# A change to a kernel

A Trainium2 kernel in Tile for eight cores. Each change is traced through the code before it is run; then its result is given, and at the end why.

## The inputs

From the reference program:

~~~python
D_MODEL = 1024
BATCH = 1
SEQ = 512
DEPTH = 2
N_A_LAYERS = DEPTH // 2
N_B_LAYERS = DEPTH - N_A_LAYERS
HEAD_DIM = 64
A_HEADS = D_MODEL // HEAD_DIM
A_WIDTH = A_HEADS * HEAD_DIM
B_WINDOWS = (128, 512, 2048)
B_DILATIONS = (1, 4, 16)
B_GROUPS = len(B_DILATIONS)
B_HEADS_PER_GROUP = D_MODEL // (2 * HEAD_DIM)
B_HEADS = B_GROUPS * B_HEADS_PER_GROUP
B_WIDTH = B_HEADS * HEAD_DIM
B_OUT_WIDTH = B_HEADS_PER_GROUP * HEAD_DIM
BLOCK = 128
NUM_BUCKETS = 32
MAX_DISTANCE = 2048
N_GROUPS = 4
EXPERTS_PER_GROUP = 4
N_EXPERTS = N_GROUPS * EXPERTS_PER_GROUP
TOP_K = 2
D_EXPERT = D_MODEL // 2
EPS = 1e-6
NEG = -1e30
SCALE = HEAD_DIM ** -0.5
kernel_name = "fox_dilated_yoco_hmoe"
_drawn_inputs = setup_float32
def setup_float32(seed: int = 0) -> dict:
    key = jax.random.key(0)
    ks = jax.random.split(key, 24)
    f32 = jnp.float32
    def nrm(k, shape, scale):
        return scale * jax.random.normal(k, shape, f32)
    def gain(k, shape):
        return 1.0 + 0.05 * jax.random.normal(k, shape, f32)
    res = (2 * DEPTH) ** -0.5
    return {
        "x": jax.random.normal(ks[0], (BATCH, SEQ, D_MODEL), f32),
        "a_norm": gain(ks[1], (N_A_LAYERS, D_MODEL)),
        "a_w_in": nrm(ks[2], (N_A_LAYERS, D_MODEL, 3 * A_WIDTH + A_HEADS), D_MODEL ** -0.5),
        "a_b_f": 2.0 + 0.5 * jax.random.normal(ks[3], (N_A_LAYERS, A_HEADS), f32),
        "a_q_gain": gain(ks[4], (N_A_LAYERS, HEAD_DIM)),
        "a_k_gain": gain(ks[5], (N_A_LAYERS, HEAD_DIM)),
        "a_w_out": nrm(ks[6], (N_A_LAYERS, A_WIDTH, D_MODEL), A_WIDTH ** -0.5 * res),
        "kv_norm": gain(ks[7], (D_MODEL,)),
        "kv_w": nrm(ks[8], (D_MODEL, 2 * B_WIDTH), D_MODEL ** -0.5),
        "kv_k_gain": gain(ks[9], (HEAD_DIM,)),
        "rel_bias": nrm(ks[10], (NUM_BUCKETS, B_HEADS), 0.5),
        "b_norm": gain(ks[11], (N_B_LAYERS, D_MODEL)),
        "b_w_q": nrm(ks[12], (N_B_LAYERS, D_MODEL, B_WIDTH), D_MODEL ** -0.5),
        "b_q_gain": gain(ks[13], (N_B_LAYERS, HEAD_DIM)),
        "b_w_out": nrm(ks[14], (N_B_LAYERS, B_OUT_WIDTH, D_MODEL), B_OUT_WIDTH ** -0.5 * res),
        "ffn_norm": gain(ks[15], (DEPTH, D_MODEL)),
        "moe_w_group": nrm(ks[16], (DEPTH, D_MODEL, N_GROUPS), D_MODEL ** -0.5),
        "moe_b_group": nrm(ks[17], (DEPTH, N_GROUPS), 0.01),
        "moe_w_expert": nrm(ks[18], (DEPTH, D_MODEL, N_EXPERTS), D_MODEL ** -0.5),
        "moe_b_expert": nrm(ks[19], (DEPTH, N_EXPERTS), 0.01),
        "moe_w_gate": nrm(ks[20], (DEPTH, N_EXPERTS, D_MODEL, D_EXPERT), D_MODEL ** -0.5),
        "moe_w_up": nrm(ks[21], (DEPTH, N_EXPERTS, D_MODEL, D_EXPERT), D_MODEL ** -0.5),
        "moe_w_down": nrm(ks[22], (DEPTH, N_EXPERTS, D_EXPERT, D_MODEL), D_EXPERT ** -0.5 * res),
    }
def setup_float32(seed=0):
    import zlib
    import numpy as np
    out = dict(_drawn_inputs(seed))
    spreads = {}
    factors = {'a_q_gain': 4.479,
     'a_k_gain': 3.84,
     'kv_norm': 6.537,
     'kv_k_gain': 8.0,
     'b_norm': 7.496,
     'b_q_gain': 8.0,
     'moe_b_group': 6.325,
     'moe_b_expert': 7.592}
    for name, (base, spread) in spreads.items():
        noise = np.random.default_rng([zlib.crc32(name.encode()), seed]).standard_normal(out[name].shape)
        drawn = base * np.exp(spread * noise) if base else spread * noise
        out[name] = __import__('jax').numpy.asarray(drawn.astype(out[name].dtype))
    for name, factor in factors.items():
        out[name] = (out[name] * factor).astype(out[name].dtype)
    return out
def setup_inputs():
    return {k: jnp.asarray(v).astype(jnp.bfloat16) for k, v in setup_float32(0).items()}
~~~

## The kernel

This version passes the check below. Parts that the changes do not touch are left out, as marked.

~~~python
import math
from contextlib import ExitStack
import numpy as np
import ml_dtypes
from concourse import mybir, bass
from concourse.kernels.custom_comms.mesh import tile_mesh_einops_device
F32 = mybir.dt.float32
F16 = mybir.dt.float16
BF = mybir.dt.bfloat16
ACT = mybir.ActivationFunctionType
OP = mybir.AluOpType
AX = mybir.AxisListType
G8 = [list(range(8))]
S = 512
D = 1024
EPS = 1e-6
NEG = -1e30
CAP = 96
BROW = {"0q": (0, 384, 0, False), "0k": (384, 384, 0, True), "1q": (768, 256, 1, False),
        "1k": (1024, 256, 1, True), "2q": (1280, 256, 2, False), "2k": (1536, 256, 2, True)}
BL = 1792
def input_shard_spec():
    e8 = (None, ("core_a", "core_b", "hbm"), None, None)
    return {"moe_w_gate": e8, "moe_w_up": e8, "moe_w_down": e8}
def _bucket(dist):
    d = np.maximum(dist, 16).astype(np.float32)
    large = 16 + (np.log(d / np.float32(16)) / np.float32(math.log(2048 / 16)) * np.float32(16)).astype(np.int32)
    large = np.minimum(large, 31)
    return np.where(dist < 16, dist, large)
def _consts():
# ... lines 31 to 39 left out
    cb = np.concatenate([blk, mask, mask.T, tri, ones], axis=1).astype(bf)
    iota = np.tile(r[None, :].astype(np.float32), (128, 1))
    oh = np.zeros((33, BL), np.float32)
    def rows(o, n, g, delta):
        step = (1, 4, 4)[g]
        ok = (delta >= 0) & ((delta <= 128) if g < 2 else (delta % 4 == 0))
        bk = np.where(ok, _bucket(np.maximum(delta, 0) * step), 32)
        oh[bk, o + np.arange(n)] = 1.0
    for name, (o, n, g, up) in BROW.items():
        m = np.arange(n)
        rows(o, n, g, m - 127 if up else n - 129 - m if g == 0 else 127 - m)
    qr = np.tile(np.array([-64.0, -1.0, 0.0])[:, None], (1, 2 * S)).astype(np.float16)
    return dict(idb=idn.astype(bf), idh=idn.astype(np.float16), cb=cb, iota=iota.astype(np.float16), oh=oh.astype(bf),
                cf=np.concatenate([tri_in, pair], axis=1), qr=qr)
def kernel(tc, ins, outs):
    nc = tc.nc
    pid = nc.partition_id()
    cd = {k: nc.inline_tensor(a, name="k_" + k) for k, a in _consts().items()}
    x_d = ins["x"][0]
    SYNC = mybir.DependencyInfo(mybir.DependencyClass.Sync, mybir.DependencyReason.DATA)
    def after(d, *ups):
        for u in ups:
            tc.add_manual_dep(d.ins, u.ins.name, SYNC, reason="pace")
        return d
    with ExitStack() as es:
        sb = es.enter_context(tc.sbuf_pool(name="sb", bufs=1))
        wk = es.enter_context(tc.sbuf_pool(name="wk", bufs=2))
        ps = es.enter_context(tc.psum_pool(name="ps", bufs=1))
        dr = es.enter_context(tc.tile_pool(name="dr", bufs=1, space=bass.MemoryType.DRAM))
        def mmt(shape, dt=F32, name="mm"):
            return ps.tile(shape, dt, tag="mm", bufs=5, name=name)
        def tpt(shape, dt, name="tp"):
            return ps.tile(shape, dt, tag="tp", bufs=2, name=name)
        def act_t(shape, dt=F32, name="ac"):
            return ps.tile(shape, dt, tag="ac", bufs=1, name=name)
        V, A, T, P_, SP = nc.vector, nc.scalar, nc.tensor, nc.gpsimd, nc.sync
        ET = mybir.EngineType
        inorder = {ET.PE, ET.Activation, ET.DVE}
        A.preload_act_table_set("natural_log_exp_and_others")
        xt = sb.tile([128, 4, D], BF, tag="p8", name="xt")
        for t in range(4):
            SP.dma_start(out=xt[:, t], in_=x_d[t * 128:(t + 1) * 128, :])
        anb = sb.tile([128, D], BF, name="anb")
        A.dma_start(out=anb[:], in_=ins["a_norm"][0].partition_broadcast(128))
        identt = sb.tile([128, 128], F16, name="identt")
        ident = identt[:]
        A.dma_start(out=identt[:], in_=cd["idh"][:, :])
        wa = sb.tile([128, 8, 386], BF, name="wa")
        win = ins["a_w_in"][0].rearrange("(k p) e -> p k e", p=128)
        SP.dma_start(out=wa[:, :, 384:386], in_=win[:, :, bass.ds(pid * 2 + 3072, 2)])
        for j in (2, 1, 0):
            SP.dma_start(out=wa[:, :, j * 128:(j + 1) * 128], in_=win[:, :, bass.ds(pid * 128 + j * 1024, 128)])
        idbt = sb.tile([128, 128], BF, name="idbt")
        identb = idbt[:]
        A.dma_start(out=idbt[:], in_=cd["idb"][:, :])
        nrm = sb.tile([20, 128], BF, name="nrm")
        cb = sb.tile([128, 640], BF, name="cb")
        cf = sb.tile([128, 256], F32, name="cf")
        def bcast(src, n, name):
            t = sb.tile([128, n], BF, name=name)
            P_.dma_start(out=t[:], in_=src.partition_broadcast(128))
            return t
        bfb = bcast(ins["a_b_f"][0, bass.ds(pid * 2, 2)], 2, "bfb")
        for i, src in enumerate((ins["a_q_gain"][0], ins["a_k_gain"][0], ins["b_q_gain"][0], ins["kv_k_gain"][:])):
            A.dma_start(out=nrm[16 + i:17 + i, :].rearrange("o (a d) -> o a d", a=2), in_=src.unsqueeze(0).unsqueeze(0).to_broadcast([1, 2, 64]))
        A.dma_start(out=nrm[0:8, :], in_=ins["kv_norm"][:].rearrange("(k p) -> k p", p=128))
        A.dma_start(out=nrm[8:16, :], in_=ins["b_norm"][0].rearrange("(k p) -> k p", p=128))
        A.dma_start(out=cb[:], in_=cd["cb"][:, :])
        A.dma_start(out=cf[:], in_=cd["cf"][:, :])
        blkb, maskb, maskT, trib, onesb = (cb[:, i * 128:(i + 1) * 128] for i in range(5))
        tri_f, pair = cf[:, 0:128], cf[:, 128:256]
        qa = sb.tile([67, 2, S], F16, name="qa")
        ka = sb.tile([67, 2, S], F16, name="ka")
        A.dma_start(out=qa[64:67].rearrange("p h s -> p (h s)"), in_=cd["qr"][:, :])
        iotat = sb.tile([128, 128], F16, name="iotat")
        iota = iotat[:]
        P_.dma_start(out=iotat[:], in_=cd["iota"][:, :])
        rel = sb.tile([33, 3], BF, name="rel")
        P_.memset(rel[32:33, :], NEG)
        P_.dma_start(out=rel[0:32, :].unsqueeze(2), in_=ins["rel_bias"].rearrange("b (g h) -> b g h", g=3)[:, :, bass.ds(pid, 1)])
        oh = sb.tile([33, BL], BF, tag="hB", name="oh")
        P_.dma_start(out=oh[:], in_=cd["oh"][:, :])
        xloc = sb.tile([128, 512], BF, name="xloc")
# ... lines 123 to 125 left out
        for l in range(2):
            t = sb.tile([128, 512], BF, name=f"fng{l}")
# ... lines 128 to 130 left out
            t = sb.tile([64, 20], BF, name=f"rb{l}")
# ... lines 132 to 134 left out
            t = sb.tile([128, 8, 20], BF, name=f"wr{l}")
            wr.append(t)
        def load_wr(l):
            SP.dma_start(out=wr[l][:, :, 0:4], in_=ins["moe_w_group"][l].rearrange("(k p) e -> p k e", p=128))
            SP.dma_start(out=wr[l][:, :, 4:20], in_=ins["moe_w_expert"][l].rearrange("(k p) e -> p k e", p=128))
        load_wr(0)
        wao = sb.tile([128, 8, D], BF, tag="r16", name="wao")
        SP.dma_start(out=wao[:], in_=ins["a_w_out"][0].rearrange("(k p) e -> p k e", p=128))
        W = {}
        def load_w(l, nm, e, *ups):
            src = ins["moe_w_" + nm]
            n = 4 if nm == "down" else 8
            t = sb.tile([128, n, D if nm == "down" else 512], BF, tag=f"w_{nm}{e}", name=f"w_{nm}{l}{e}")
            after(SP.dma_start(out=t[:], in_=src[l, e].rearrange("(k p) f -> p k f", p=128)), *ups)
            W[l, nm, e] = t
        load_w(0, "gate", 0)
        load_w(0, "up", 0)
        load_w(0, "gate", 1)
        load_w(0, "up", 1)
        epsb = sb.tile([128, 1], F32, name="epsb")
        P_.memset(epsb[:], EPS)
        ones64 = sb.tile([128, 64], F16, name="ones64")
        P_.memset(ones64[:], 1.0)
        onesf = sb.tile([128, 128], F32, name="onesf")
        P_.memset(onesf[:], 1.0)
        cumx = sb.tile([128, 4, 2, 3], F16, name="cumx")
        P_.memset(cumx[:], 1.0)
        nmx = sb.tile([128, 4, 2, 3], F16, name="nmx")
        P_.memset(nmx[:], -1.0)
        P_.memset(nmx[:, :, :, 0:1], -64.0)
        def lnexp_rsqrt(out, in_, scale, tmp):
            A.activation(tmp, in_, ACT.Ln, bias=epsb[0:in_.shape[0], :], scale=scale)
            A.activation(out, tmp, ACT.Exp, scale=-0.5)
        oT = sb.tile([128, 8, 64], F16, name="oT")
        ng = sb.tile([128, 20], F32, name="ng")
        xT = sb.tile([128, 8, S], F16, tag="x8", name="xT")
        ssx = sb.tile([128, 4], F32, name="ssx")
        rx = sb.tile([128, 4], F32, name="rx")
        v = sb.tile([128, 4, 128], F16, name="v")
        def norm_rows(pp, half, name):
            cs = slice(half * 256, half * 256 + 256)
            sq = wk.tile([128, 256], BF, tag="sq", name=name + "sq")
            A.activation(sq[:], pp[:, cs], ACT.Square)
            ssp = mmt([128, 256], F32, name + "ss")
            T.matmul(ssp[:], blkb, sq[:], start=True, stop=True)
            rk = wk.tile([128, 256], F32, tag="rk", name=name + "rk")
            lnexp_rsqrt(rk[:], ssp[:], 1.0 / 64, rk[:])
            return rk
        with tc.manual_schedule(engines=inorder):
            pv = mmt([128, 4, 128], F32, "pv")
            fp = act_t([128, 4, 2], F32, "fp")
            xns = []
            for t in range(4):
                junk = wk.tile([128, D], BF, tag="junk", bufs=1, name="junk")
                if t % 2:
                    V.scalar_tensor_tensor(junk[:], xt[:, t], 1.0, xt[:, t], OP.mult, OP.mult, accum_out=ssx[:, t:t + 1])
                else:
                    A.activation(junk[:], xt[:, t], ACT.Square, accum_out=ssx[:, t:t + 1])
                lnexp_rsqrt(rx[:, t:t + 1], ssx[:, t:t + 1], 1.0 / D, rx[:, t:t + 1])
                xn = wk.tile([128, D], F16, tag="xn16", name="xn16")
                V.scalar_tensor_tensor(xn[:], xt[:, t], rx[:, t:t + 1], anb[:], OP.mult, OP.mult)
                tp = tpt([128, 8, 128], F16, "xtp")
                for k in range(8):
                    T.transpose(tp[:, k], xn[:, k * 128:(k + 1) * 128], ident)
                A.copy(xT[:, :, t * 128:(t + 1) * 128], tp[:])
# ... lines 200 to 204 left out
            zf = sb.tile([128, 4, 2], F32, name="zf")
            V.tensor_tensor(zf[:], fp[:], bfb[:].unsqueeze(1).to_broadcast([128, 4, 2]), OP.add)
            zflat = zf[:].rearrange("p t h -> p (t h)")
            za = sb.tile([128, 8], F32, name="za")
            V.scalar_tensor_tensor(za[:], zflat, -1.0, zflat, OP.mult, OP.min)
            ze = sb.tile([128, 8], F32, name="ze")
            A.activation(ze[:], za[:], ACT.Exp)
            A.activation(ze[:], ze[:], ACT.Ln, bias=1.0)
            lf = sb.tile([128, 4, 2], F32, name="lf")
            V.scalar_tensor_tensor(lf[:].rearrange("p t h -> p (t h)"), zflat, 0.0, ze[:], OP.min, OP.subtract)
            A.copy(v[:], pv[:])
# ... lines 216 to 218 left out
            cp = act_t([128, 4, 2], F32, "cp")
# ... lines 220 to 224 left out
            rks = [norm_rows(pk, 0, "k0")]
            for k in range(8):
                T.matmul(pq[:], wa[:, k, 0:128], xT[:, k], start=(k == 0), stop=(k == 7))
                if k == 2:
                    rks.append(norm_rows(pk, 1, "k1"))
# ... lines 230 to 233 left out
            for half in range(2):
                cs = slice(half * 256, half * 256 + 256)
                for h in range(2):
                    hp = slice(h * 64, (h + 1) * 64)
                    V.tensor_tensor(ka[0:64, h, cs], pk[hp, cs], rks[half][hp, :], OP.mult)
            A.copy(ka[64:67], kc[:])
            ng_ps = act_t([128, 20], BF, "ng_ps")
            T.transpose(ng_ps[:], nrm[:], identb[0:20, 0:20])
            V.tensor_copy(ng[:], ng_ps[:])
            gq = sb.tile([128, 2], F32, name="gq")
            V.scalar_tensor_tensor(gq[:, 0:1], ng[:, 16:17], 0.125, ng[:, 17:18], OP.mult, OP.mult)
            V.scalar_tensor_tensor(gq[:, 1:2], ng[:, 18:19], 0.125, ng[:, 19:20], OP.mult, OP.mult)
            rqs = [norm_rows(pq, half, f"q{half}") for half in range(2)]
            for half in range(2):
                cs = slice(half * 256, half * 256 + 256)
                for h in range(2):
                    hp = slice(h * 64, (h + 1) * 64)
                    V.scalar_tensor_tensor(qa[0:64, h, cs], pq[hp, cs], gq[hp, 0:1], rqs[half][hp, :], OP.mult, OP.mult)
            pTs = {}
            def s_max(t):
                N = (t + 1) * 128
                ts = slice(t * 128, N)
                for h in range(2):
                    sc = mmt([128, N], F32, "sc")
                    T.matmul(sc[:], qa[0:66, h, ts], ka[0:66, h, 0:N], start=True, stop=False)
                    T.matmul(sc[:, ts], ident, maskb, start=False, stop=True)
                    V.tensor_reduce(nmx[:, t, h, 2:3], sc[:], AX.X, OP.max, negate=True)
            def s_row(t):
                nt = tpt([3, 2, 128], F16, "nt")
                for h in range(2):
                    T.transpose(nt[:, h], nmx[:, t, h], ident)
                V.tensor_copy(qa[64:67, :, t * 128:(t + 1) * 128], nt[:])
            def s_exp(t):
                ts = slice(t * 128, (t + 1) * 128)
                for h in range(2):
                    st = mmt([128, t + 1, 128], F32, "st")
                    for b in range(t + 1):
                        T.matmul(st[:, b], ka[:, h, b * 128:(b + 1) * 128], qa[:, h, ts], start=True, stop=(b < t))
                    T.matmul(st[:, t], ident, maskT, start=False, stop=True)
                    pT = wk.tile([128, 4, 128], F16, tag=f"pT{h}", name="pT")
                    A.activation(pT[:, 0:t + 1], st[:], ACT.Exp)
                    pTs[t, h] = pT
            def s_pv(t):
                po = mmt([128, 2, 128], F32, "po")
                for o in range(2):
                    for b in range(t + 1):
                        for h in range(2):
                            hp = slice(h * 64, (h + 1) * 64)
                            T.matmul(po[hp, o], ones64[:] if o else v[:, b, hp], pTs[t, h][:, b], start=(b == 0), stop=(b == t))
                rd = wk.tile([128, 128], F32, name="rd")
                V.reciprocal(rd[:], po[:, 1])
                V.tensor_tensor(oT[:, 2 * t:2 * t + 2, :].rearrange("p a b -> p (a b)"), po[:, 0], rd[:], OP.mult)
            s_max(0)
            s_max(1)
            s_row(0)
            s_exp(0)
            s_max(2)
            s_row(1)
            s_exp(1)
            s_pv(0)
            s_max(3)
            s_row(2)
            s_exp(2)
            s_pv(1)
            s_row(3)
            s_exp(3)
            s_pv(2)
            s_pv(3)
        def gather(out, in_, pat, **kw):
            tile_mesh_einops_device(tc, out, in_, repeat=pat, replica_groups=G8, **kw)
        def a2a(out, in_, pat, **kw):
            tile_mesh_einops_device(tc, out, in_, rearrange=pat, replica_groups=G8, **kw)
        oR = sb.tile([128, 8, 64], F16, name="oR")
        a2a(oR[:], oT[:], "R p S f -> S p R f")
        brow = sb.tile([128, BL], BF, tag="hA", name="brow")
        bias = {}
        def build_bias():
            relb = sb.tile([33, 3, 128], BF, name="relb")
            V.tensor_copy(relb[:], rel[:].unsqueeze(2).to_broadcast([33, 3, 128]))
            for g, (o, n) in enumerate(((0, 768), (768, 512), (1280, 512))):
                for i, c0 in enumerate(range(o, o + n, n // 2)):
                    pp = mmt([128, n // 2], F32, "bb")
                    T.matmul(pp[:], relb[:, g], oh[:, c0:c0 + n // 2], start=True, stop=True)
                    (V.tensor_copy if i else A.copy)(brow[:, c0:c0 + n // 2], pp[:])
            bscr = dr.tile([128, BL], BF, name="bscr")
            SP.dma_start(out=bscr[:], in_=brow[:])
            bs = bscr[:]
            for nm, (o, n, g, up) in BROW.items():
                t = sb.tile([128, n - 128], BF, name="bias" + nm)
                SP.dma_start(out=t[:], in_=bass.AP(bs.tensor, bs.offset + o + 127, [[BL - 1, 128], [1, n - 128]]))
                bias[nm] = t
        def out_proj(lhs, w, n, res, h):
            pp = mmt([128, 512], F32, "opj")
            first = None
            for r in range(8):
                for hf in range(2):
                    i = T.matmul(pp[hf * 64:(hf + 1) * 64, :], lhs[:, r], w[:, r, hf * 512:(hf + 1) * 512], start=(r == 0), stop=(r == 7))
                    first = first or i
            V.tensor_tensor(h[:], res[:], pp[:], OP.add)
            return first
        def rstd_of(h):
            ss = wk.tile([128, 1], F32, name="ss")
            junk = wk.tile([128, D], BF, tag="junk", bufs=1, name="junk2")
            A.activation(junk[:, 0:512], h[:], ACT.Square, accum_out=ss[:])
            sp = act_t([128, 1], F32, "ssp")
            T.matmul(sp[:], pair, ss[:], start=True, stop=True)
            rs = wk.tile([128, 1], F32, name="rs")
            lnexp_rsqrt(rs[:], sp[:], 1.0 / D, rs[:])
            return rs
        h1 = sb.tile([128, 512], F32, name="h1")
        first_op = out_proj(oR, wao, 8, xloc, h1)
        def moe(l, h, hout):
            marks = {}
            u = sb.tile([128, 512], F16, tag="t_u", name=f"u{l}")
# ... lines 348 to 352 left out
            uT = sb.tile([128, 4, 128], F16, tag="t_uT", name=f"uT{l}")
# ... lines 354 to 357 left out
            xn = sb.tile([128, 512], F16, tag="t_xn", name=f"xn{l}")
            V.scalar_tensor_tensor(xn[:], h[:], rs[:], fng[l][:], OP.mult, OP.mult)
            xg = sb.tile([128, 8, 512], F16, tag="x8", name=f"xg{l}")
            gather(xg[:], xn[:], "R (q p) c -> S (R p) q c", sizes={"q": 8})
            L = wk.tile([64, 20], F32, name="L")
            V.scalar_tensor_tensor(L[:], lp[:], rs[0:64, :], rbias[l][:], OP.mult, OP.add)
            ngm = wk.tile([64, 1], F32, name="ngm")
            V.tensor_reduce(ngm[:], L[:, 0:4], AX.X, OP.max, negate=True)
            eg = wk.tile([64, 4], F32, name="eg")
            gs = wk.tile([64, 1], F32, name="gs")
            A.activation(eg[:], L[:, 0:4], ACT.Exp, bias=ngm[:], accum_out=gs[:])
            gm = wk.tile([64, 4], F32, name="gm")
            V.tensor_scalar(gm[:], L[:, 0:4], ngm[:], 0.0, OP.add, OP.is_lt)
            el = wk.tile([64, 4, 4], F32, name="el")
            V.scalar_tensor_tensor(el[:], gm[:].unsqueeze(2).to_broadcast([64, 4, 4]), NEG, L[:, 4:20].rearrange("p (g e) -> p g e", g=4), OP.mult, OP.add)
            m8 = wk.tile([64, 8], F32, name="m8")
            elf = el[:].rearrange("p g e -> p (g e)")
            V.max(m8[:], elf)
            nm1 = wk.tile([64, 1], F32, name="nm1")
            V.tensor_scalar(nm1[:], m8[:, 0:1], -1.0, None, OP.mult)
            ee = wk.tile([64, 16], F32, name="ee")
            A.activation(ee[:], elf, ACT.Exp, bias=nm1[:])
            gu = wk.tile([64, 16], F32, name="gu")
            dn = wk.tile([64, 1], F32, name="dn")
# ... lines 382 to 384 left out
            Gt = sb.tile([64, 16], F32, tag="t_Gt", name=f"Gt{l}")
            V.tensor_scalar(Gt[:], gu[:], dn[:], None, OP.mult)
            Ga = sb.tile([128, 4, 16], F32, tag="t_Ga", name=f"Ga{l}")
            gather(Ga[:], Gt[:], "R (t p) c -> S (R p) t c", sizes={"t": 4})
            m = sb.tile([128, 4, 2], BF, tag="t_m", name=f"m{l}")
            marks["g"] = V.tensor_scalar(m[:], Ga[:, :, bass.ds(pid * 2, 2)], 0.0, None, OP.is_gt)
            g16 = sb.tile([128, 4, 2], F16, tag="t_g16", name=f"g16{l}")
# ... lines 392 to 396 left out
            pm = sb.tile([128, 4, 2], F32, tag="t_pm", name=f"pm{l}")
            V.tensor_scalar(pm[:], m[:], -1000.0, 1000.0, OP.mult, OP.add)
            V.tensor_tensor(pm[:], pm[:], pos[:], OP.add)
            P = sb.tile([128, 4, 2, CAP], F16, tag="t_P", name=f"P{l}")
# ... lines 401 to 403 left out
            xs = sb.tile([128, 8, 2 * CAP], F16, tag="t_xs", name=f"xs{l}")
# ... lines 405 to 412 left out
            PT = sb.tile([CAP, 2, S], F16, tag="t_PT", name=f"PT{l}")
            gsl = sb.tile([CAP, 2], F32, tag="t_gsl", name=f"gsl{l}")
            for e in range(2):
# ... lines 416 to 421 left out
                sg = wk.tile([128, 4, CAP], F32, name="sg")
                A.activation(sg[:], pg[:], ACT.Silu)
                hid = wk.tile([128, 4, CAP], BF, name="hid")
# ... lines 425 to 434 left out
            y = sb.tile([CAP, 2, D], BF, tag="t_y", name=f"y{l}")
            A.preload_act_table_set("natural_log_exp_and_others")
# ... lines 437 to 445 left out
            part = sb.tile([128, 8, 512], BF, tag="p8", name=f"part{l}")
            rc = sb.tile([128, 8, 512], BF, tag="r8", name=f"rc{l}")
# ... lines 448 to 465 left out
        h2 = sb.tile([128, 512], F32, name="h2")
        wkv = sb.tile([128, 8, 576], BF, name="wkv")
        wbo = sb.tile([64, 8, D], BF, tag="r16", name="wbo")
        load_w(0, "down", 0, first_op)
# ... lines 470 to 477 left out
        wkf = wkv[:].bitcast(F16)
        for k in range(8):
            for o, n in ((0, 3), (64, 3), (384, 3)):
                c = 8 + k if o == 0 else k
# ... lines 482 to 486 left out
        after(SP.dma_start(out=wbo[:], in_=ins["b_w_out"][0].rearrange("(k p) e -> p k e", p=64)), mk["g"])
        load_wr(1)
        qc = sb.tile([65, 3, S], F16, name="qc")
        kc2 = sb.tile([65, 3, S], F16, name="kc2")
        P_.memset(kc2[64:65], 1.0)
        v0 = sb.tile([128, 4, 128], F16, name="v0")
        v12 = sb.tile([128, 4, 2, 128], F16, name="v12")
        P_.memset(v0[:], 1.0)
        P_.memset(v12[:], 1.0)
        mT = sb.tile([64, 8, 64], F16, name="mT")
        nm0 = sb.tile([128, 4], F16, name="nm0")
        nm12 = sb.tile([128, 2, 4], F16, name="nm12")
        rs = rstd_of(h2)
        hs16 = sb.tile([128, 512], F16, name="hs16")
        V.tensor_scalar(hs16[:], h2[:], rs[:], None, OP.mult)
        tp = tpt([128, 4, 128], F16, "hstp")
        for k in range(4):
            T.transpose(tp[:, k], hs16[:, k * 128:(k + 1) * 128], ident)
        hsT = sb.tile([128, 2, 4, 64], F16, name="hsT")
        V.tensor_copy(hsT[:], tp[:].rearrange("p k (h f) -> p h k f", h=2))
        xall = sb.tile([128, 8, 512], F16, tag="x8", name="xall")
        gather(xall[:], hsT[:].rearrange("p h k f -> p (h k) f"), "R p k f -> S p k (R f)")
        cmark = {}
        def perm(ap):
            return ap.rearrange("p (j r) -> p r j", r=4)
        with tc.manual_schedule(engines=inorder):
            pqks = {}
            def projC(g):
                pp = mmt([128, S], F32, "pqk")
                for k in range(8):
                    rhs = xall[:, k] if g == 0 else perm(xall[:, k])
                    cmark[g] = T.matmul(pp[:], wkf[:, k, g * 128:(g + 1) * 128], rhs, start=(k == 0), stop=(k == 7))
                pqks[g] = pp
            def normC(g):
                pp = pqks[g]
                for half in range(2):
                    cs = slice(half * 256, half * 256 + 256)
                    rk = norm_rows(pp, half, f"c{half}")
                    V.scalar_tensor_tensor(qc[0:64, g, cs], pp[0:64, cs], gq[0:64, 1:2], rk[0:64, :], OP.mult, OP.mult)
                    V.tensor_tensor(kc2[0:64, g, cs], pp[64:128, cs], rk[64:128, :], OP.mult)
            def s12(g):
                sc = mmt([128, 4, 128], F32, "sc12")
                for r in range(4):
                    rs_ = slice(r * 128, (r + 1) * 128)
                    T.matmul(sc[:, r], qc[0:64, g, rs_], kc2[0:64, g, rs_], start=(r == 0), stop=False)
                T.matmul(sc[:], ident, bias[f"{g}q"][:].unsqueeze(1).to_broadcast([128, 4, 128]), start=False, stop=True)
                V.tensor_reduce(nm12[:, g - 1, :], sc[:], AX.X, OP.max, negate=True)
            def s0():
                for ts in ((0, 1), (2, 3)):
                    sc = mmt([128, 2, 256], F32, "sc0")
                    for t in ts:
                        o = 0 if t else 128
                        T.matmul(sc[:, t % 2, o:256], qc[0:64, 0, t * 128:(t + 1) * 128], kc2[0:64, 0, max(t - 1, 0) * 128:(t + 1) * 128], start=(t % 2 == 0), stop=False)
                        T.matmul(sc[:, t % 2, o:256], ident, bias["0q"][:, o:256], start=False, stop=(t % 2 == 1))
                    if ts[0] == 0:
                        V.tensor_reduce(nm0[:, 0:1], sc[:, 0, 128:256], AX.X, OP.max, negate=True)
                        V.tensor_reduce(nm0[:, 1:2], sc[:, 1], AX.X, OP.max, negate=True)
                    else:
                        V.tensor_reduce(nm0[:, 2:4], sc[:], AX.X, OP.max, negate=True)
            projC(1)
            projC(2)
            normC(1)
            projC(0)
            normC(2)
            s12(1)
            pv0 = act_t([128, 4, 64], F32, "pv0")
            for t in range(4):
                for k in range(8):
                    T.matmul(pv0[:, t], xall[:, k, t * 128:(t + 1) * 128], wkf[:, k, 384:448], start=(k == 0), stop=(k == 7))
            normC(0)
            s12(2)
            A.copy(v0[:, :, 0:64], pv0[:])
            pv12 = act_t([128, 4, 128], F32, "pv12")
            for r in range(2):
                for k in range(8):
                    T.matmul(pv12[:, r], perm(xall[:, k])[:, r], wkf[:, k, 448:576], start=(k == 0), stop=(k == 7))
            s0()
            V.tensor_tensor(nm12[:, 0], nm12[:, 0], nm12[:, 1], OP.min)
            for r in range(2, 4):
                for k in range(8):
                    T.matmul(pv12[:, r], perm(xall[:, k])[:, r], wkf[:, k, 448:576], start=(k == 0), stop=(k == 7))
# ... lines 568 to 573 left out
            r12 = sb.tile([1, S], F16, name="r12")
# ... lines 575 to 580 left out
            for g in (1, 2):
# ... lines 582 to 586 left out
                ex[g] = wk.tile([128, 4, 128], F16, tag="ex12", name="ex12")
                A.activation(ex[g][:], st[:], ACT.Exp)
            for b0 in (0, 2):
# ... lines 590 to 594 left out
                e = wk.tile([128, 512], F16, tag="ex0", name="ex0")
# ... lines 596 to 604 left out
            rd = sb.tile([64, S], F32, name="rdc")
            V.reciprocal(rd[:], po[64:128, :])
# ... lines 607 to 610 left out
        mR = sb.tile([64, 8, 64], F16, name="mR")
        a2a(mR[:], mT[:], "R p S f -> S p R f")
        h3 = sb.tile([128, 512], F32, name="h3")
        out_proj(mR, wbo, 8, h2, h3)
        h4 = sb.tile([128, 512], BF, name="h4")
        moe(1, h3, h4)
        fin = sb.tile([128, 8, 512], BF, name="fin")
# ... lines 618 to 623 left out
~~~

## The check

Each version is built for the chip and then run in the instruction-level simulator with its race detector on. The run must end, and the outputs must be finite and agree with the reference within bounds. A version can fail by a data race, a semaphore race, a deadlock, NaN or inf, wrong values, a read of memory that it has not written, or a refusal by the build. The simulator fills memory that was never written with NaN and refuses most reads of bytes that still belong to an earlier tile. Tile gives a tile its slot at its first write; tiles of one tag take their slots in the order in which the code first writes them, while other ready work may be reordered; a deadlock over slots is found when the kernel is built.

## Change 1, to the kernel above

~~~diff
--- before.py
+++ after.py
@@ -77,40 +77,52 @@
         inorder = {ET.PE, ET.Activation, ET.DVE}
         A.preload_act_table_set("natural_log_exp_and_others")
         xt = sb.tile([128, 4, D], BF, tag="p8", name="xt")
+        nrm = sb.tile([28, 128], BF, name="nrm")
+        idbt = sb.tile([128, 128], BF, name="idbt")
+        identb = idbt[:]
+        SP.dma_start(out=idbt[:], in_=cd["idb"][:, :])
+        SP.dma_start(out=nrm[0:8, :], in_=ins["a_norm"][0].rearrange("(k p) -> k p", p=128))
         for t in range(4):
             SP.dma_start(out=xt[:, t], in_=x_d[t * 128:(t + 1) * 128, :])
-        anb = sb.tile([128, D], BF, name="anb")
-        A.dma_start(out=anb[:], in_=ins["a_norm"][0].partition_broadcast(128))
-        identt = sb.tile([128, 128], F16, name="identt")
-        ident = identt[:]
-        A.dma_start(out=identt[:], in_=cd["idh"][:, :])
         wa = sb.tile([128, 8, 386], BF, name="wa")
         win = ins["a_w_in"][0].rearrange("(k p) e -> p k e", p=128)
+        cb = sb.tile([128, 640], BF, name="cb")
+        cf = sb.tile([128, 256], F32, name="cf")
         SP.dma_start(out=wa[:, :, 384:386], in_=win[:, :, bass.ds(pid * 2 + 3072, 2)])
         for j in (2, 1, 0):
             SP.dma_start(out=wa[:, :, j * 128:(j + 1) * 128], in_=win[:, :, bass.ds(pid * 128 + j * 1024, 128)])
-        idbt = sb.tile([128, 128], BF, name="idbt")
-        identb = idbt[:]
-        A.dma_start(out=idbt[:], in_=cd["idb"][:, :])
-        nrm = sb.tile([20, 128], BF, name="nrm")
-        cb = sb.tile([128, 640], BF, name="cb")
-        cf = sb.tile([128, 256], F32, name="cf")
+            if j == 2:
+                SP.dma_start(out=cf[:], in_=cd["cf"][:, :])
+            if j == 1:
+                SP.dma_start(out=cb[:], in_=cd["cb"][:, :])
+        identt = sb.tile([128, 128], F16, name="identt")
+        ident = identt[:]
+        SP.dma_start(out=identt[:], in_=cd["idh"][:, :])
         def bcast(src, n, name):
             t = sb.tile([128, n], BF, name=name)
             P_.dma_start(out=t[:], in_=src.partition_broadcast(128))
             return t
+        epsb = sb.tile([128, 1], F32, name="epsb")
+        P_.memset(epsb[:], EPS)
+        onesf = sb.tile([128, 128], F32, name="onesf")
+        P_.memset(onesf[:], 1.0)
         bfb = bcast(ins["a_b_f"][0, bass.ds(pid * 2, 2)], 2, "bfb")
+        ones64 = sb.tile([128, 64], F16, name="ones64")
+        P_.memset(ones64[:], 1.0)
+        cumx = sb.tile([128, 4, 2, 3], F16, name="cumx")
+        P_.memset(cumx[:], 1.0)
+        nmx = sb.tile([128, 4, 2, 3], F16, name="nmx")
+        P_.memset(nmx[:], -1.0)
+        P_.memset(nmx[:, :, :, 0:1], -64.0)
         for i, src in enumerate((ins["a_q_gain"][0], ins["a_k_gain"][0], ins["b_q_gain"][0], ins["kv_k_gain"][:])):
-            A.dma_start(out=nrm[16 + i:17 + i, :].rearrange("o (a d) -> o a d", a=2), in_=src.unsqueeze(0).unsqueeze(0).to_broadcast([1, 2, 64]))
-        A.dma_start(out=nrm[0:8, :], in_=ins["kv_norm"][:].rearrange("(k p) -> k p", p=128))
-        A.dma_start(out=nrm[8:16, :], in_=ins["b_norm"][0].rearrange("(k p) -> k p", p=128))
-        A.dma_start(out=cb[:], in_=cd["cb"][:, :])
-        A.dma_start(out=cf[:], in_=cd["cf"][:, :])
+            P_.dma_start(out=nrm[24 + i:25 + i, :].rearrange("o (a d) -> o a d", a=2), in_=src.unsqueeze(0).unsqueeze(0).to_broadcast([1, 2, 64]))
+        P_.dma_start(out=nrm[8:16, :], in_=ins["kv_norm"][:].rearrange("(k p) -> k p", p=128))
+        P_.dma_start(out=nrm[16:24, :], in_=ins["b_norm"][0].rearrange("(k p) -> k p", p=128))
         blkb, maskb, maskT, trib, onesb = (cb[:, i * 128:(i + 1) * 128] for i in range(5))
         tri_f, pair = cf[:, 0:128], cf[:, 128:256]
         qa = sb.tile([67, 2, S], F16, name="qa")
         ka = sb.tile([67, 2, S], F16, name="ka")
-        A.dma_start(out=qa[64:67].rearrange("p h s -> p (h s)"), in_=cd["qr"][:, :])
+        P_.dma_start(out=qa[64:67].rearrange("p h s -> p (h s)"), in_=cd["qr"][:, :])
         iotat = sb.tile([128, 128], F16, name="iotat")
         iota = iotat[:]
         P_.dma_start(out=iotat[:], in_=cd["iota"][:, :])
@@ -147,63 +159,70 @@
             t = sb.tile([128, n, D if nm == "down" else 512], BF, tag=f"w_{nm}{e}", name=f"w_{nm}{l}{e}")
             after(SP.dma_start(out=t[:], in_=src[l, e].rearrange("(k p) f -> p k f", p=128)), *ups)
             W[l, nm, e] = t
-        load_w(0, "gate", 0)
-        load_w(0, "up", 0)
-        load_w(0, "gate", 1)
-        load_w(0, "up", 1)
-        epsb = sb.tile([128, 1], F32, name="epsb")
-        P_.memset(epsb[:], EPS)
-        ones64 = sb.tile([128, 64], F16, name="ones64")
-        P_.memset(ones64[:], 1.0)
-        onesf = sb.tile([128, 128], F32, name="onesf")
-        P_.memset(onesf[:], 1.0)
-        cumx = sb.tile([128, 4, 2, 3], F16, name="cumx")
-        P_.memset(cumx[:], 1.0)
-        nmx = sb.tile([128, 4, 2, 3], F16, name="nmx")
-        P_.memset(nmx[:], -1.0)
-        P_.memset(nmx[:, :, :, 0:1], -64.0)
+        for e in range(2):
+            for nm in ("gate", "up"):
+                load_w(0, nm, e)
+        load_w(0, "down", 0)
         def lnexp_rsqrt(out, in_, scale, tmp):
             A.activation(tmp, in_, ACT.Ln, bias=epsb[0:in_.shape[0], :], scale=scale)
             A.activation(out, tmp, ACT.Exp, scale=-0.5)
         oT = sb.tile([128, 8, 64], F16, name="oT")
-        ng = sb.tile([128, 20], F32, name="ng")
+        ng = sb.tile([128, 28], F32, name="ng")
         xT = sb.tile([128, 8, S], F16, tag="x8", name="xT")
         ssx = sb.tile([128, 4], F32, name="ssx")
         rx = sb.tile([128, 4], F32, name="rx")
+        ec = sb.tile([128, 4], F32, name="ec")
+        dg = sb.tile([128, 4, 128], BF, name="dg")
         v = sb.tile([128, 4, 128], F16, name="v")
-        def norm_rows(pp, half, name):
+        gq = sb.tile([128, 2], F32, name="gq")
+        def row_sq(pp, name):
+            sq = wk.tile([128, S], BF, tag="sq", name=name + "sq")
+            A.activation(sq[:], pp[:], ACT.Square)
+            return sq
+        def row_sum(sq, extra, name):
+            ssp = tpt([128, S], F32, name + "ss")
+            if extra is not None:
+                T.matmul(ssp[:], onesb, extra, start=True, stop=False)
+            T.matmul(ssp[:], blkb, sq[:], start=extra is None, stop=True)
+            return ssp
+        def row_rs(ssp, half, eps, name):
             cs = slice(half * 256, half * 256 + 256)
-            sq = wk.tile([128, 256], BF, tag="sq", name=name + "sq")
-            A.activation(sq[:], pp[:, cs], ACT.Square)
-            ssp = mmt([128, 256], F32, name + "ss")
-            T.matmul(ssp[:], blkb, sq[:], start=True, stop=True)
-            rk = wk.tile([128, 256], F32, tag="rk", name=name + "rk")
-            lnexp_rsqrt(rk[:], ssp[:], 1.0 / 64, rk[:])
+            rk = wk.tile([128, 256], F32, tag="rk", bufs=4, name=name + "rk")
+            A.activation(rk[:], ssp[:, cs], ACT.Ln, bias=epsb[:] if eps else 0.0, scale=1.0 / 64)
+            A.activation(rk[:], rk[:], ACT.Exp, scale=-0.5)
             return rk
+        def halves():
+            for half in range(2):
+                yield half, slice(half * 256, half * 256 + 256)
+        def dummy(n, rhs):
+            if n:
+                pp = tpt([128, S], F32, "warm")
+                for i in range(n):
+                    T.matmul(pp[:], ident, rhs, start=True, stop=True)
         with tc.manual_schedule(engines=inorder):
+            ng_ps = act_t([128, 28], BF, "ng_ps")
+            T.transpose(ng_ps[:, 0:8], nrm[0:8, :], identb[0:8, 0:8])
+            V.tensor_copy(ng[:, 0:8], ng_ps[:, 0:8])
+            for t in range(4):
+                tp = tpt([128, 8, 128], BF, "xtp")
+                for k in range(8):
+                    T.transpose(tp[:, k], xt[:, t, k * 128:(k + 1) * 128], identb)
+                V.tensor_tensor(xT[:, :, t * 128:(t + 1) * 128], tp[:], ng[:, 0:8].unsqueeze(2).to_broadcast([128, 8, 128]), OP.mult)
+                junk = wk.tile([128, D], BF, tag="junk", bufs=1, name="junk")
+                A.activation(junk[:], xt[:, t], ACT.Square, accum_out=ssx[:, t:t + 1])
+            lnexp_rsqrt(rx[:], ssx[:], 1.0 / D, rx[:])
+            V.tensor_scalar(ec[:], ssx[:], 64 * EPS / D, 64 * EPS * EPS, OP.mult, OP.add)
+            V.tensor_tensor(dg[:], identb.unsqueeze(1).to_broadcast([128, 4, 128]), ec[:].unsqueeze(2).to_broadcast([128, 4, 128]), OP.mult)
             pv = mmt([128, 4, 128], F32, "pv")
             fp = act_t([128, 4, 2], F32, "fp")
-            xns = []
-            for t in range(4):
-                junk = wk.tile([128, D], BF, tag="junk", bufs=1, name="junk")
-                if t % 2:
-                    V.scalar_tensor_tensor(junk[:], xt[:, t], 1.0, xt[:, t], OP.mult, OP.mult, accum_out=ssx[:, t:t + 1])
-                else:
-                    A.activation(junk[:], xt[:, t], ACT.Square, accum_out=ssx[:, t:t + 1])
-                lnexp_rsqrt(rx[:, t:t + 1], ssx[:, t:t + 1], 1.0 / D, rx[:, t:t + 1])
-                xn = wk.tile([128, D], F16, tag="xn16", name="xn16")
-                V.scalar_tensor_tensor(xn[:], xt[:, t], rx[:, t:t + 1], anb[:], OP.mult, OP.mult)
-                tp = tpt([128, 8, 128], F16, "xtp")
-                for k in range(8):
-                    T.transpose(tp[:, k], xn[:, k * 128:(k + 1) * 128], ident)
-                A.copy(xT[:, :, t * 128:(t + 1) * 128], tp[:])
             for t in range(4):
                 for k in range(8):
                     T.matmul(fp[:, t], xT[:, k, t * 128:(t + 1) * 128], wa[:, k, 384:386], start=(k == 0), stop=(k == 7))
                 for k in range(8):
                     T.matmul(pv[:, t], xT[:, k, t * 128:(t + 1) * 128], wa[:, k, 256:384], start=(k == 0), stop=(k == 7))
             zf = sb.tile([128, 4, 2], F32, name="zf")
-            V.tensor_tensor(zf[:], fp[:], bfb[:].unsqueeze(1).to_broadcast([128, 4, 2]), OP.add)
+            V.tensor_tensor(zf[:], fp[:], rx[:].unsqueeze(2).to_broadcast([128, 4, 2]), OP.mult)
+            V.tensor_tensor(zf[:], zf[:], bfb[:].unsqueeze(1).to_broadcast([128, 4, 2]), OP.add)
             zflat = zf[:].rearrange("p t h -> p (t h)")
             za = sb.tile([128, 8], F32, name="za")
             V.scalar_tensor_tensor(za[:], zflat, -1.0, zflat, OP.mult, OP.min)
@@ -212,43 +231,48 @@
             A.activation(ze[:], ze[:], ACT.Ln, bias=1.0)
             lf = sb.tile([128, 4, 2], F32, name="lf")
             V.scalar_tensor_tensor(lf[:].rearrange("p t h -> p (t h)"), zflat, 0.0, ze[:], OP.min, OP.subtract)
-            A.copy(v[:], pv[:])
+            for t in range(4):
+                V.tensor_scalar(v[:, t], pv[:, t], rx[:, t:t + 1], None, OP.mult)
             pk, pq = mmt([128, S], F32, "pk"), mmt([128, S], F32, "pq")
             for k in range(8):
                 T.matmul(pk[:], wa[:, k, 128:256], xT[:, k], start=(k == 0), stop=(k == 7))
+            sqk = row_sq(pk, "k")
+            for k in range(3):
+                T.matmul(pq[:], wa[:, k, 0:128], xT[:, k], start=(k == 0), stop=False)
+            ssk = row_sum(sqk, dg[:].rearrange("p t c -> p (t c)"), "k")
+            rk = {}
+            for half, cs in halves():
+                rk[half] = row_rs(ssk, half, False, "k")
             cp = act_t([128, 4, 2], F32, "cp")
             for t in range(4):
                 for w in range(t + 1):
                     T.matmul(cp[:, t], tri_f if w == t else onesf[:], lf[:, w], start=(w == 0), stop=(w == t))
             V.tensor_scalar(cumx[:, :, :, 0], cp[:], 1.0 / 64, None, OP.mult)
             V.scalar_tensor_tensor(cumx[:, :, :, 1], cumx[:, :, :, 0], -64.0, cp[:], OP.mult, OP.add)
-            rks = [norm_rows(pk, 0, "k0")]
-            for k in range(8):
-                T.matmul(pq[:], wa[:, k, 0:128], xT[:, k], start=(k == 0), stop=(k == 7))
-                if k == 2:
-                    rks.append(norm_rows(pk, 1, "k1"))
+            for k in range(3, 8):
+                T.matmul(pq[:], wa[:, k, 0:128], xT[:, k], start=False, stop=(k == 7))
+            sqq = row_sq(pq, "q")
             kc = tpt([3, 2, S], F16, "kc")
             for h in range(2):
                 for t in range(4):
                     T.transpose(kc[:, h, t * 128:(t + 1) * 128], cumx[:, t, h], ident)
-            for half in range(2):
-                cs = slice(half * 256, half * 256 + 256)
+            ng_ps2 = act_t([128, 28], BF, "ng_ps2")
+            T.transpose(ng_ps2[:], nrm[:], identb[0:28, 0:28])
+            V.tensor_copy(ng[:, 8:28], ng_ps2[:, 8:28])
+            V.scalar_tensor_tensor(gq[:, 0:1], ng[:, 24:25], 0.125, ng[:, 25:26], OP.mult, OP.mult)
+            V.scalar_tensor_tensor(gq[:, 1:2], ng[:, 26:27], 0.125, ng[:, 27:28], OP.mult, OP.mult)
+            ssq = row_sum(sqq, dg[:].rearrange("p t c -> p (t c)"), "q")
+            rq = {}
+            for half, cs in halves():
                 for h in range(2):
                     hp = slice(h * 64, (h + 1) * 64)
-                    V.tensor_tensor(ka[0:64, h, cs], pk[hp, cs], rks[half][hp, :], OP.mult)
-            A.copy(ka[64:67], kc[:])
-            ng_ps = act_t([128, 20], BF, "ng_ps")
-            T.transpose(ng_ps[:], nrm[:], identb[0:20, 0:20])
-            V.tensor_copy(ng[:], ng_ps[:])
-            gq = sb.tile([128, 2], F32, name="gq")
-            V.scalar_tensor_tensor(gq[:, 0:1], ng[:, 16:17], 0.125, ng[:, 17:18], OP.mult, OP.mult)
-            V.scalar_tensor_tensor(gq[:, 1:2], ng[:, 18:19], 0.125, ng[:, 19:20], OP.mult, OP.mult)
-            rqs = [norm_rows(pq, half, f"q{half}") for half in range(2)]
-            for half in range(2):
-                cs = slice(half * 256, half * 256 + 256)
+                    V.tensor_tensor(ka[0:64, h, cs], pk[hp, cs], rk[half][hp, :], OP.mult)
+                rq[half] = row_rs(ssq, half, False, "q")
+                A.copy(ka[64:67, half], kc[:, half])
+            for half, cs in halves():
                 for h in range(2):
                     hp = slice(h * 64, (h + 1) * 64)
-                    V.scalar_tensor_tensor(qa[0:64, h, cs], pq[hp, cs], gq[hp, 0:1], rqs[half][hp, :], OP.mult, OP.mult)
+                    V.scalar_tensor_tensor(qa[0:64, h, cs], pq[hp, cs], gq[hp, 0:1], rq[half][hp, :], OP.mult, OP.mult)
             pTs = {}
             def s_max(t):
                 N = (t + 1) * 128
@@ -274,28 +298,29 @@
                     A.activation(pT[:, 0:t + 1], st[:], ACT.Exp)
                     pTs[t, h] = pT
             def s_pv(t):
-                po = mmt([128, 2, 128], F32, "po")
-                for o in range(2):
+                po = act_t([128, 2, 128], F32, "po")
+                for o in (1, 0):
                     for b in range(t + 1):
                         for h in range(2):
                             hp = slice(h * 64, (h + 1) * 64)
                             T.matmul(po[hp, o], ones64[:] if o else v[:, b, hp], pTs[t, h][:, b], start=(b == 0), stop=(b == t))
                 rd = wk.tile([128, 128], F32, name="rd")
-                V.reciprocal(rd[:], po[:, 1])
+                A.activation(rd[:], po[:, 1], ACT.Ln)
+                A.activation(rd[:], rd[:], ACT.Exp, scale=-1.0)
                 V.tensor_tensor(oT[:, 2 * t:2 * t + 2, :].rearrange("p a b -> p (a b)"), po[:, 0], rd[:], OP.mult)
             s_max(0)
             s_max(1)
+            s_max(2)
             s_row(0)
+            s_max(3)
+            s_row(1)
             s_exp(0)
-            s_max(2)
-            s_row(1)
+            s_row(2)
             s_exp(1)
             s_pv(0)
-            s_max(3)
-            s_row(2)
+            s_row(3)
             s_exp(2)
             s_pv(1)
-            s_row(3)
             s_exp(3)
             s_pv(2)
             s_pv(3)
@@ -309,7 +334,7 @@
         bias = {}
         def build_bias():
             relb = sb.tile([33, 3, 128], BF, name="relb")
-            V.tensor_copy(relb[:], rel[:].unsqueeze(2).to_broadcast([33, 3, 128]))
+            tc.keep_in_program_order(V.tensor_copy(relb[:], rel[:].unsqueeze(2).to_broadcast([33, 3, 128])))
             for g, (o, n) in enumerate(((0, 768), (768, 512), (1280, 512))):
                 for i, c0 in enumerate(range(o, o + n, n // 2)):
                     pp = mmt([128, n // 2], F32, "bb")
@@ -433,7 +458,7 @@
                     T.matmul(gp[:], P[:, t, e], g16[:, t, e:e + 1], start=(t == 0), stop=(t == 3))
                 V.tensor_copy(gsl[:, e:e + 1], gp[:])
             y = sb.tile([CAP, 2, D], BF, tag="t_y", name=f"y{l}")
-            A.preload_act_table_set("natural_log_exp_and_others")
+            tc.keep_in_program_order(A.preload_act_table_set("natural_log_exp_and_others"))
             for e in range(2):
                 for half in range(2):
                     pp = mmt([CAP, 512], F32, "yp")
@@ -466,7 +491,6 @@
         h2 = sb.tile([128, 512], F32, name="h2")
         wkv = sb.tile([128, 8, 576], BF, name="wkv")
         wbo = sb.tile([64, 8, D], BF, tag="r16", name="wbo")
-        load_w(0, "down", 0, first_op)
         load_w(0, "down", 1, first_op)
         mk = moe(0, h1, h2)
         build_bias()
@@ -478,7 +502,7 @@
         wkf = wkv[:].bitcast(F16)
         for k in range(8):
             for o, n in ((0, 3), (64, 3), (384, 3)):
-                c = 8 + k if o == 0 else k
+                c = 16 + k if o == 0 else 8 + k
                 if o < 384:
                     vi, vo = (w[:, k, 0:384].rearrange("p (g c) -> p g c", g=3)[:, :, o:o + 64] for w in (wkv, wkf))
                 else:
@@ -511,19 +535,18 @@
             return ap.rearrange("p (j r) -> p r j", r=4)
         with tc.manual_schedule(engines=inorder):
             pqks = {}
-            def projC(g):
-                pp = mmt([128, S], F32, "pqk")
-                for k in range(8):
+            def projC(g, ks):
+                if 0 in ks:
+                    pqks[g] = mmt([128, S], F32, "pqk")
+                for k in ks:
                     rhs = xall[:, k] if g == 0 else perm(xall[:, k])
-                    cmark[g] = T.matmul(pp[:], wkf[:, k, g * 128:(g + 1) * 128], rhs, start=(k == 0), stop=(k == 7))
-                pqks[g] = pp
-            def normC(g):
+                    cmark[g] = T.matmul(pqks[g][:], wkf[:, k, g * 128:(g + 1) * 128], rhs, start=(k == 0), stop=(k == 7))
+            def normC(g, ssp):
                 pp = pqks[g]
-                for half in range(2):
-                    cs = slice(half * 256, half * 256 + 256)
-                    rk = norm_rows(pp, half, f"c{half}")
-                    V.scalar_tensor_tensor(qc[0:64, g, cs], pp[0:64, cs], gq[0:64, 1:2], rk[0:64, :], OP.mult, OP.mult)
-                    V.tensor_tensor(kc2[0:64, g, cs], pp[64:128, cs], rk[64:128, :], OP.mult)
+                rk = {half: row_rs(ssp, half, True, "c") for half in range(2)}
+                for half, cs in halves():
+                    V.scalar_tensor_tensor(qc[0:64, g, cs], pp[0:64, cs], gq[0:64, 1:2], rk[half][0:64, :], OP.mult, OP.mult)
+                    V.tensor_tensor(kc2[0:64, g, cs], pp[64:128, cs], rk[half][64:128, :], OP.mult)
             def s12(g):
                 sc = mmt([128, 4, 128], F32, "sc12")
                 for r in range(4):
@@ -543,28 +566,36 @@
                         V.tensor_reduce(nm0[:, 1:2], sc[:, 1], AX.X, OP.max, negate=True)
                     else:
                         V.tensor_reduce(nm0[:, 2:4], sc[:], AX.X, OP.max, negate=True)
-            projC(1)
-            projC(2)
-            normC(1)
-            projC(0)
-            normC(2)
+            def proj_v0(ts):
+                for t in ts:
+                    for k in range(8):
+                        T.matmul(pv0[:, t], xall[:, k, t * 128:(t + 1) * 128], wkf[:, k, 384:448], start=(k == 0), stop=(k == 7))
+            def proj_v12(rs_):
+                for r in rs_:
+                    for k in range(8):
+                        T.matmul(pv12[:, r], perm(xall[:, k])[:, r], wkf[:, k, 448:576], start=(k == 0), stop=(k == 7))
+            dummy(8, hsT[:].rearrange("p h k f -> p (h k f)"))
+            projC(1, range(8))
+            sq = row_sq(pqks[1], "c1")
+            projC(2, range(4))
+            normC(1, row_sum(sq, None, "c1"))
+            projC(2, range(4, 8))
+            sq = row_sq(pqks[2], "c2")
+            projC(0, range(4))
+            normC(2, row_sum(sq, None, "c2"))
+            projC(0, range(4, 8))
+            sq = row_sq(pqks[0], "c0")
+            pv0 = act_t([128, 4, 64], F32, "pv0")
+            pv12 = mmt([128, 4, 128], F32, "pv12")
+            proj_v0(range(4))
+            normC(0, row_sum(sq, None, "c0"))
             s12(1)
-            pv0 = act_t([128, 4, 64], F32, "pv0")
-            for t in range(4):
-                for k in range(8):
-                    T.matmul(pv0[:, t], xall[:, k, t * 128:(t + 1) * 128], wkf[:, k, 384:448], start=(k == 0), stop=(k == 7))
-            normC(0)
+            proj_v12(range(2))
             s12(2)
             A.copy(v0[:, :, 0:64], pv0[:])
-            pv12 = act_t([128, 4, 128], F32, "pv12")
-            for r in range(2):
-                for k in range(8):
-                    T.matmul(pv12[:, r], perm(xall[:, k])[:, r], wkf[:, k, 448:576], start=(k == 0), stop=(k == 7))
             s0()
             V.tensor_tensor(nm12[:, 0], nm12[:, 0], nm12[:, 1], OP.min)
-            for r in range(2, 4):
-                for k in range(8):
-                    T.matmul(pv12[:, r], perm(xall[:, k])[:, r], wkf[:, k, 448:576], start=(k == 0), stop=(k == 7))
+            proj_v12(range(2, 4))
             nr = tpt([1, 2, S], F16, "nr")
             for t in range(4):
                 T.transpose(nr[:, 0, t * 128:(t + 1) * 128], nm0[:, t:t + 1], ident)
@@ -603,7 +634,8 @@
                 n = 256 if b < 3 else 128
                 T.matmul(po[:, b * 128:b * 128 + n], v0[:, b], ex[0, b // 2 * 2][:, (b % 2) * 256:(b % 2) * 256 + n], start=False, stop=(b == 3))
             rd = sb.tile([64, S], F32, name="rdc")
-            V.reciprocal(rd[:], po[64:128, :])
+            A.activation(rd[:], po[64:128, :], ACT.Ln)
+            A.activation(rd[:], rd[:], ACT.Exp, scale=-1.0)
             V.tensor_tensor(mT[:].rearrange("p a b -> p (a b)"), po[0:64, :], rd[:], OP.mult)
         for e in range(2):
             for nm in ("gate", "up", "down"):
~~~

### Trace

1. The hunks, in order.
   - Loads: `anb` goes. `nrm` grows to 28 rows (a_norm 0:8, kv_norm 8:16, b_norm 16:24, gains 24:28). `idbt`, `cf`, `cb` and `identt` move to SP, and the small loads move to `P_`. The memsets move up.
   - Weights: `load_w(0, "down", 0)` moves early, with no `ups`.
   - Helpers: `norm_rows` becomes `row_sq` (`sq`, [128,512] BF), `row_sum` (tag `tp`) and `row_rs` (`rk`, 4 bufs). `ec`, `dg` and `dummy` are new.
   - Layer A: raw x is transposed and multiplied by the gain. rstd is applied to `fp` and `pv` afterwards. `ng_ps` and `ng_ps2` use tag `ac`.
   - Attention A: `po` moves to `ac`, the reciprocal becomes Ln/Exp, and the calls are reordered.
   - `keep_in_program_order` appears twice. The wkv gain columns shift by 8.
   - Layer C: `projC` is split, `pv12` moves to `mm`, eight warm matmuls are added, and the final reciprocal becomes Ln/Exp.

2. Are all `nrm` bytes written before they are read? The first transpose reads `nrm[0:8, :]`, which the SP DMA writes. The second reads `nrm[:]`: 0:8 from SP, 8:16 and 16:24 from `P_`, and 24 to 27 from the loop with i = 0..3. That covers 28 rows with no gap. `identb[0:28, 0:28]` comes from the full [128,128] load. `ng[:, 0:8]` and `ng[:, 8:28]` together cover 28 columns.

3. Do the column users match? `gq` uses 24,25 (a_q, a_k) and 26,27 (b_q, kv_k), which is the loop order. For wkv, `c = 16 + k if o == 0 else 8 + k`: o = 0 is the query part and takes b_norm, and the others take kv_norm. Each index is the old one plus 8.

4. Is the deferred norm the same mathematics? Let r² = 1/(ss/D + EPS). The old k was kraw·r, normalised by rsqrt(mean(k²) + EPS). Substituting gives kraw·rsqrt(mean(kraw²) + EPS(ss/D + EPS)). `ec` is ss·64·EPS/D + 64·EPS², and `row_rs` multiplies by 1/64, so the term agrees. `dg[q, t, c]` is identity times `ec[q, t]`, so `onesb` against it puts the value of token t·128+c on every partition, assuming the left-out `ones` block is what its name says. `v` and `zf` receive rx per token row, and the bias is added after that product. Dropping the separate EPS in `row_rs(..., False)` is therefore right.

5. Do the accumulation flags in `row_sum` hold? With `extra`, the first matmul has `start=True` over all 512 columns and the second has `start=extra is None`, which is False, so it adds. Without it, the only matmul starts. [128,512] F32 is 2048 bytes, one bank. In `pq`, k = 0 starts, 1..7 do not, and the interleaved `ssk` lies in another bank. By the Trainium skill's PSUM rule, a start clears bits only in its own bank and quadrants.

6. Does `po` keep its sums when o runs (1, 0)? For o = 1, b = 0..t completes on both h before o = 0 starts. The o = 0 start clears bits but not data, and o = 1 needs no more adds. The two h groups use partitions 0:64 and 64:128, which are different quadrants. Sound.

7. Tag `ac`, one slot, in first-write order: `ng_ps`, `fp`, `cp`, `ng_ps2`, `po`×4. `fp` waits for the DVE copy of `ng[:, 0:8]`, which is first in DVE order. `cp` waits for `zf`. `ng_ps2` waits for the two `cumx` ops, which stand before its copy. `po`(1) waits for the `oT` product of t = 0, which waits for ACT's Ln/Exp; on ACT those follow `s_exp(1)` and precede `s_exp(2)`. No later PE work is needed for any of these, so no cycle arises.

8. Tag `tp`, two slots: `xtp`×4, `ssk`, `kc`, `ssq`, `nt`×4. `xtp`(2) waits for the DVE product of t = 0. `ssq` needs `ssk`'s slot, freed by two `row_rs` calls on ACT that come before `row_sq(pq)`. `nt`(0) needs the slot of `ssq` or of `kc`; `ssq`'s is freed first, since its second `row_rs` call stands before `kc`'s second copy on ACT. Each `A.copy(ka[64:67, half], kc[:, half])` copies one head h for all tokens, so the pair covers the old copy.

9. Tag `pT{h}`, two slots: `s_exp(2)` writes after `s_pv(0)`, and `s_exp(3)` after `s_pv(1)`. Both precede in the new call order. `s_max(t)` precedes `s_row(t)` for every t, so rows 64:66 of `qa` still hold the constants when the maximum is taken. For the `mm` slots the eight `sc` tiles are freed by DVE reduces. `s_row(0)`'s copy stands before the reduces of t = 3, but its PE transposes come before those matmuls too.

10. Layer C. `tp`: `warm`, c1, c2, c0, `nr`. `warm` is never read, but PE writes fill it, its operands `ident` and `hsT` are written, and it is released after the matmuls. c0 needs c1's slot, freed by ACT. `mm`: pqk1, pqk2, pqk0, then sc12(1), which is written before `pv12`: five live at most. sc12(2) takes pqk1's bank, released by `normC(1)` on DVE earlier. s0's tiles take pqk2 or pqk0, whose readers also precede. The left-out lines hold `pv12`'s copy, and only one `mm` slot more is occupied than before. `pqks[g]` is made when 0 is in `ks`, and the second half uses `start=(k == 0)` False.

11. Does ACT Ln meet zero or a missing table? The A denominator contains exp of about 0 at the maximum. `po[64:128, :]` in C is likewise a sum with the row maximum subtracted (those lines are partly out). Ln and Exp share the set `natural_log_exp_and_others`, as the Trainium skill's ScalarE page states. A read at partition 64 with a write at 0 starts on quadrant boundaries. `bias=0.0` is an immediate, which that page allows.

12. Operands: `xT`'s product has one PSUM input (`tp`) and one SBUF input. bf16 transposes write bf16 with unit step and even runs. No GpSimd instruction touches PSUM. `P_` DMAs keep dtypes equal. `anb`, the old `xns` and `norm_rows` have no printed reader left.

13. Space per partition: +1 KiB `dg`, +1 KiB `sq`, +2 KiB `rk`, −2 KiB `anb`, −4 KiB `xn16`. The total shrinks. `w_down0` has its own tag, so the early load needs no release. `keep_in_program_order` is a builder call whose effect is not printed; nothing visible makes its order conflict.

14. Weighing: nothing certain or likely was found. The riskiest new access is `ssp` in tag `tp` against `kc` and `nt`, closed by the two `row_rs` calls standing before `sqq` on ACT. The version should run to the end with matching values.

Verdict before the run: it passes the check (chance of passing: 85 in 100).

### Result

The version passed the check.

## Why change 1 passed

A near version deadlocked:

~~~text
concourse.bass_interp.DeadlockException: Deadlock detected!
Tile fp_260 (needed by I-261, InstMatmult from kernel.py::220) is waiting for a slot of tag 'ac' of pool 'ps' (bufs=1); all of that tag's slots are held by ng_ps_204.
If the tiles on a line above must be live at the same time, raise bufs= for their tag or give some of them another tag.
Core 0, ins I-262, InstMatmult from kernel.py::220 deadlocked waiting for instruction I-261, InstMatmult from kernel.py::220 to start in instruction I-262
Core 0, ins I-263, InstMatmult from kernel.py::220 deadlocked waiting for instruction I-262, InstMatmult from kernel.py::220 to start in instruction I-263
[cut]
~~~

From that version to this one:

~~~diff
--- before.py
+++ after.py
@@ -257,6 +257,7 @@
                 for t in range(4):
                     T.transpose(kc[:, h, t * 128:(t + 1) * 128], cumx[:, t, h], ident)
-            T.transpose(ng_ps[:], nrm[:], identb[0:28, 0:28])
-            V.tensor_copy(ng[:, 8:28], ng_ps[:, 8:28])
+            ng_ps2 = act_t([128, 28], BF, "ng_ps2")
+            T.transpose(ng_ps2[:], nrm[:], identb[0:28, 0:28])
+            V.tensor_copy(ng[:, 8:28], ng_ps2[:, 8:28])
             V.scalar_tensor_tensor(gq[:, 0:1], ng[:, 24:25], 0.125, ng[:, 25:26], OP.mult, OP.mult)
             V.scalar_tensor_tensor(gq[:, 1:2], ng[:, 26:27], 0.125, ng[:, 27:28], OP.mult, OP.mult)
~~~

The place most easily broken is tag `ac`, which `act_t` gives `bufs=1`. The change uses it for two `nrm` transposes, an early one for columns 0:8 and a late one for 8:28, with `fp` and `cp` first written between them.

What keeps it right is `ng_ps2 = act_t([128, 28], BF, "ng_ps2")`. The last accessor of `ng_ps` is then `V.tensor_copy(ng[:, 0:8], ng_ps[:, 0:8])`, which stands ahead of `fp`'s matmuls. `ng_ps2` is first written after both `cumx` operations have read `cp`, so one slot passes along `ng_ps`, `fp`, `cp`, `ng_ps2`.

The near version wrote the late transpose into `ng_ps[:]`. That tile was released only after the late copy, but PE runs in order here and `fp`'s matmuls precede that transpose. The message names this pair: `fp_260` waits for a slot of `ac`, held by `ng_ps_204`. Tile finds this while building, so no program reached a chip.

The deciding rule, from the check's text and from Tile's release of a tile, which depends on all its accessors: a tile holds its slot from first write until its last accessor finishes. The earlier kernel had one `ng_ps`, written after `cp`, with a single transpose and copy.

The trace in hindsight. The forecast was right. Step 7 decided it: it lists `ng_ps`, `fp`, `cp`, `ng_ps2` and `po` in first-write order on the single `ac` slot and names the readers that free `ng_ps`, `fp`, `cp` and the first `po`; it leaves unsaid that `po`(0) waits for the copy out of `ng_ps2`. 

Step 14 picked the `tp` slots as riskiest, while the near version shows `ac` was the tag that broke when one tile spanned the sequence. Steps 4 (the ones block), 10 (the copy of `pv12`), and 11 (the lines before `po` in layer C) rested on left-out lines; step 13 rested on an unprinted effect of `keep_in_program_order`. The pass settles these for the simulator; the chip was not run.

To carry over. When a change moves part of a tile's use earlier in an in-order schedule, on a tag with one slot, check whether a later use of the same tile stays behind another tile's first write; if it does, give the late use its own tile, raise `bufs=` for the tag, or give one of the tiles another tag.
